# A change to a kernel

A Trainium2 kernel in raw Bass. Each change is traced through the code before it is run; then its result is given, and at the end why.

## The inputs

From the reference program:

~~~python
D_MODEL = 1024
BATCH = 1
SEQ = 256
DEPTH = 1
PLE_DIM = 256
MLA_HEADS = 8
QK_NOPE_DIM = 64
QK_ROPE_DIM = 32
V_HEAD_DIM = 64
Q_LORA_RANK = 384
KV_LORA_RANK = 256
ROPE_THETA = 10000.0
Q_BLOCK = 128
CONV_CHANNELS = 512
CONV_WIDTH = 31
MLA_WIDTH = MLA_HEADS * V_HEAD_DIM
D_MIX = MLA_WIDTH + CONV_CHANNELS
IN_PROJ_DIM = Q_LORA_RANK + KV_LORA_RANK + QK_ROPE_DIM + 2 * CONV_CHANNELS
D_FF = 2816
FFN_CONV_WIDTH = 3
NORM_EPS = 1e-6
DEPTH_2 = 2
CHUNK = 64
N_META = 16
DIFF_HEADS = 4
DIFF_HEAD_DIM = 64
DIFF_V_DIM = 2 * DIFF_HEAD_DIM
FOX_HEADS = 8
FOX_HEAD_DIM = 64
DIFF_QK_W = DIFF_HEADS * 2 * DIFF_HEAD_DIM
DIFF_V_W = DIFF_HEADS * DIFF_V_DIM
FOX_W = FOX_HEADS * FOX_HEAD_DIM
EVEN_IN_W = 2 * DIFF_QK_W + DIFF_V_W + 3 * FOX_W + FOX_HEADS
EVEN_MIX_W = DIFF_V_W + FOX_W
RET_HEADS = 4
RET_QK_DIM = D_MODEL // RET_HEADS
RET_V_DIM = 2 * RET_QK_DIM
RET_QK_W = RET_HEADS * RET_QK_DIM
RET_V_W = RET_HEADS * RET_V_DIM
RET_IN_W = 2 * RET_QK_W + 2 * RET_V_W
def setup_inputs(seed=0):
    out = dict(first_inputs(seed))
    for name, value in second_inputs(seed + 1).items():
        if name != "x":
            out[name + "_2"] = value
    return out
def setup_inputs(seed=0):
    import zlib
    import numpy as np
    out = dict(_drawn_inputs(seed))
    spreads = {}
    factors = {'g_q_a': 4.571,
     'g_kv_a': 3.035,
     'conv_b': 3.192,
     'conv_ln_b': 17.382,
     'ffn_dw_b': 8.0,
     'g_ple': 3.215,
     'diff_lambda_2': 5.55,
     'diff_subln_g_2': 35.53,
     'conv_ln_g': 2.726}
    for name, (base, spread) in spreads.items():
        noise = np.random.default_rng([zlib.crc32(name.encode()), seed]).standard_normal(out[name].shape)
        drawn = base * np.exp(spread * noise) if base else spread * noise
        out[name] = __import__('jax').numpy.asarray(drawn.astype(out[name].dtype))
    for name, factor in factors.items():
        out[name] = (out[name] * factor).astype(out[name].dtype)
    return out
~~~

## The kernel

This version passes the check below. Parts that the changes do not touch are left out, as marked.

~~~python
from contextlib import ExitStack
import numpy as np
import concourse.bass as bass
from concourse import mybir
F32 = mybir.dt.float32
F32R = mybir.dt.float32r
I32 = mybir.dt.int32
ALU = mybir.AluOpType
ACT = mybir.ActivationFunctionType
P = 128
D = 1024
KD = D // P
N1 = 256
META = 16
N2 = N1 + META
HEADS, NOPE, ROPE, VDIM = 8, 64, 32, 64
QHEAD = NOPE + ROPE
QLORA, KVLORA = 384, 256
CONV_C, TAPS = 512, 31
CT = CONV_C // P
# ... lines 21 to 24 left out
PLE = 256
# ... lines 26 to 38 left out
CH = 2048
UNITS1 = [(t, hd) for t in (1, 0) for hd in range(HEADS)]
T1_LAG, V1_LAG, N1_LAG = 2, 3, 4
XS, WS = 320, CH + 64
# ... lines 43 to 100 left out
def wait(eng, sem, value):
    if not isinstance(value, int) or value > 0:
        eng.wait_ge(sem, value)
# ... lines 104 to 117 left out
def w_half(w, c, s):
    if c in BY_TURNS:
        odd = w[:, c % 2, :].rearrange("p (a n) -> p a n", a=2)[:, :, 512 * s:512 * s + 512]
        return odd.rearrange("p a (k n) -> p k a n", k=2)
    return w[:, c % 2, w_begin(c) + 1024 * s:w_begin(c) + 1024 * s + 1024]
def raw_half(raw, c, s):
    src = raw[:, c % 2, 1024 * s:1024 * s + 1024]
    return src.rearrange("p (k a n) -> p k a n", k=2, a=2) if c in BY_TURNS else src
# ... lines 126 to 129 left out
def build(nc, a, out):
    with ExitStack() as ctx:
        def sb(name, shape, dt=F32):
            return ctx.enter_context(nc.sbuf_tensor(name, shape, dt))
        def sem(name):
            return ctx.enter_context(nc.semaphore(name))
        raw = sb("raw", [P, 2, CH])
        whi = sb("whi", [P, 2, WS], F32R)
        wlo = sb("wlo", [P, 2, WS], F32R)
# ... lines 139 to 148 left out
        sq = sb("sq", [P, 2, N2])
# ... lines 150 to 154 left out
        rstd = sb("rstd", [P, 3, N2])
        lnv = sb("lnv", [P, N2])
        mu = sb("mu", [P, N2])
        musq = sb("musq", [P, N2])
        var = sb("var", [P, N2])
        ta = sb("ta", [P, 2, N2])
        tb = sb("tb", [P, 2, N2])
        b_col = sb("b_col", [P, 4])
        ra = sb("ra", [P, 4, N2])
        fa = sb("fa", [P, 4, N2])
        ident = sb("ident", [P, P])
        ones = sb("ones", [P, P])
        eye = sb("eye", [P, 32])
        ones_row = sb("ones_row", [8, N2])
        eps = sb("eps", [P, 3])
# ... lines 170 to 175 stand in the diff
        wf = sb("wf", [P, KD, 8])
        wf_split = sb("wf_split", [P, KD, 40], F32R)
        f_bias = sb("f_bias", [8, 1])
        small = sb("small", [P, 64, 4])
        sb("x_pad", [P, -nc.sbuf_base % 512 // 4])
        f0_at = nc.sbuf_base + 4 * META
        xh_mem = sb("xh", [P, KD, XS], F32R)
        xl_mem = sb("xl", [P, KD, XS], F32R)
        xh, xl = xh_mem[:, :, 0:N2], xl_mem[:, :, 0:N2]
        xoh, xol = xh_mem[:, :, META:META + N2], xl_mem[:, :, META:META + N2]
        x1h, x1l = short_rows(xh_mem, KD, META), short_rows(xl_mem, KD, META)
# ... lines 187 to 198 left out
        xt = m1("xt", [P, 2, D])
        qt = nc.alloc_sbuf_tensor_at("qt", [P, HEADS, N1], F32, offset=arena0)
        rows_at = m1.at
        g_rows = m1("g_rows", [KD, P])
# ... lines 203 to 205 left out
        pt = ra[:, 2:4, 0:PLE]
# ... lines 207 to 220 left out
        pos_i = m1("pos_i", [P, N1], I32)
        ang = m1("ang", [P, 4, N1])
        turn = m1("turn", [P, 5])
# ... lines 224 to 260 left out
        ks = e1("ks", [P, 16, N2], F32R)
# ... lines 262 to 271 left out
        s2, oa = ta, rw
# ... lines 273 to 289 left out
        gains_at = f0_at - 4 * META
        gains = nc.alloc_sbuf_tensor_at("gains", [P, 2, D], F32, offset=gains_at)
        tok = nc.alloc_sbuf_tensor_at("tok", [P, 2, D], F32, offset=gains_at + 4 * KD * XS)
        spread, moments = acc1[:, 0:48].rearrange("p (t n) -> p t n", t=2), acc1[:, 64:68].rearrange("p (t n) -> p t n", t=2)
        log_var, inv_dev = (acc2[:, 2 * n:2 * n + 2] for n in range(2))
        for area in (m1, f1):
            assert area.at <= nc.sbuf_usable_end, (area.at, nc.sbuf_usable_end)
        for area in (e1, r1, r2):
# ... lines 298 to 303 stand in the diff
        raw_landed = [sem("raw_landed0"), sem("raw_landed1")]
        w_hi_ready, w_lo_ready = sem("w_hi_ready"), sem("w_lo_ready")
        mm_done = sem("mm_done")
        first_in, far_in, gates_in, near_in, small_in, const_in, pos_in = sem("first_in"), sem("far_in"), sem("gates_in"), sem("near_in"), sem("small_in"), sem("const_in"), sem("pos_in")
        set_up, cols_t, cols_ready = sem("set_up"), sem("cols_t"), sem("cols_ready")
        xt_done, meta_done, meta_ready, pt_done, p_hi, p_ready = sem("xt_done"), sem("meta_done"), sem("meta_ready"), sem("pt_done"), sem("p_hi"), sem("p_ready")
        tile_ready, sq_ready, acc_ready, stat_ready, rstd_ready = sem("tile_ready"), sem("sq_ready"), sem("acc_ready"), sem("stat_ready"), sem("rstd_ready")
        mu_ready, var_ready, sub_ready, norm_ready, hn_ready, post_ready, h_ready = (sem(n) for n in ("mu_ready", "var_ready", "sub_ready", "norm_ready", "hn_ready", "post_ready", "h_ready"))
        gb_hi, raw_sub, raw_out, raw_ready = sem("gb_hi"), sem("raw_sub"), sem("raw_out"), sem("raw_ready")
        xh_ready, x_ready = sem("xh_ready"), sem("x_ready")
        dve_chain, act_chain = sem("dve_chain"), sem("act_chain")
        ang_ready, trig_ready = sem("ang_ready"), sem("trig_ready")
        g_scaled, g_sig, conv_in_ready = sem("g_scaled"), sem("g_sig"), sem("conv_in_ready")
        e_late, e_first = sem("e_late"), sem("e_first")
# ... lines 318 to 324 stand in the diff
        s_done, max_ready, p_exp, p_sum, t_done, pT_ready, pv_done, o_norm, ot1_done, o_hi, o_ready = (sem(n) for n in ("s_done", "max_ready", "p_exp", "p_sum", "t_done", "pT_ready", "pv_done", "o_norm", "ot1_done", "o_hi", "o_ready"))
        u_s_done, u_max, u_exp, u_alone, u_pn, u_t_done, u_pT, u_pv, u_out, u_fhi, u_flo = (sem(n) for n in ("u_s_done", "u_max", "u_exp", "u_alone", "u_pn", "u_t_done", "u_pT", "u_pv", "u_out", "u_fhi", "u_flo"))
        gv_scaled, t0_ready, t1_ready, taps_ready, ge_ready, f_mul, f_hi, f_ready = (sem(n) for n in ("gv_scaled", "t0_ready", "t1_ready", "taps_ready", "ge_ready", "f_mul", "f_hi", "f_ready"))
        sig_ready = sem("sig_ready")
        gate_in, gate_hi, gate_lo = sem("gate_in"), sem("gate_hi"), sem("gate_lo")
        qk_hi, q_twice, qk_ready, even_v_out, even_v_turned, ve_ready, fb_done, fz_ready, fl_ready = (sem(n) for n in ("qk_hi", "q_twice", "qk_ready", "even_v_out", "even_v_turned", "ve_ready", "fb_done", "fz_ready", "fl_ready"))
# ... lines 331 to 337 stand in the diff
        rqk_ready, rv_ready, rs_done, rs_ready, ro_done, ro_ready, rsq_ready, rstat, r_rstd_ready, ron_ready = (sem(n) for n in ("rqk_ready", "rv_ready", "rs_done", "rs_ready", "ro_done", "ro_ready", "rsq_ready", "rstat", "r_rstd_ready", "ron_ready"))
        silu2_ready, y_mul, y_hi, y_ready = (sem(n) for n in ("silu2_ready", "y_mul", "y_hi", "y_ready"))
        h_turned, last_done, out_ready, stored = (sem(n) for n in ("h_turned", "last_done", "out_ready", "stored"))
# ... lines 341 to 344 left out
        def f32(ap):
            return ap.bitcast(F32)
        S_X, S_MIX, S_PRE, S_E, S_FFN, S_LN = 0, 1, 2, 3, 4, 5
# ... lines 348 to 354 stand in the diff
            at_k = slice(D * k, D * k + D)
            return (to[:, slot, at_k].rearrange("p (s h c) -> p s h c", s=2, h=HEADS),
                    src[:, slot, at_k].rearrange("p (h s c) -> p s h c", s=2, h=HEADS))
# ... lines 358 to 360 left out
        HALF_A, HALF_B = slice(0, D // 2), slice(D // 2, D)
        B_LAST = slice(3 * D // 4, D)
# ... lines 363 to 376 left out
        def taps_done(m):
            return -(-max(0, TS * (m + 1) - TAPS_BEFORE) // TAPS_BESIDE)
# ... lines 379 to 386 stand in the diff
                    sp.dma_start(dst, src).then_inc(raw_landed[slot], 16)
            def view(slot, kt, n):
                return raw[:, slot, 0:kt * n].rearrange("p (k n) -> p k n", k=kt)
            def rows(w, kt):
                return w.rearrange("(k p) n -> p k n", k=kt)
            def columns(c, slot, w, kt, col, n=256):
                half = (kt + 1) // 2
                d, s = view(slot, kt, n), rows(w, kt)[:, :, at(col, n)]
                load(c, slot, (d[:, 0:half], s[:, 0:half]), (d[:, half:kt], s[:, half:kt]))
            def loop(name, count, w, kt):
                c = C0[name]
                def turn(i):
# ... lines 399 to 401 left out
            def deep(name, w, depth):
# ... lines 403 to 405 left out
                def turn(i):
# ... lines 407 to 410 left out
                repeat(sp, 2, turn)
            w_in = a["w_in"][0]
            o3 = QLORA + KVLORA + ROPE
            for j in range(3):
                c = C0["qkv_in"] + j
# ... lines 416 to 423 stand in the diff
                else:
                    columns(c, c % 2, w_in, KD, 256 * j, 256 if j < 2 else o3 - 512)
                if j == 1:
                    for rows_of, to, starts_at in ((ROWS2, rows2, R2AT), (ROWS1, rows1, R1AT)):
                        for name, n in rows_of:
                            src = a[name]
                            src = src.rearrange({2: "a (t c) -> (a t) c", 3: "a b (t c) -> (a b t) c"}[len(src.shape)], c=P)
                            sp.dma_start(to[starts_at[name]:starts_at[name] + n, :], src).then_inc(small_in, 16)
                    sp.wait_ge(set_up, 8)
                    for j in range(TG):
                        taps = a["conv_w"][0][j:TAPS:TG, :].rearrange("i (g c) -> i g c", c=32)
# ... lines 435 to 443 stand in the diff
                load(c, c % 2, (d[:, :, 0:P], s[:, :, o3 + P * m:o3 + P * m + P]),
                     (d[:, :, P:2 * P], s[:, :, o3 + CONV_C + P * m:o3 + CONV_C + P * m + P]))
            def shifted(n, groups):
                sp.wait_ge(conv_in_ready, 2 * n + 2)
                for g in groups:
                    for j in range(TG):
                        sp.dma_start(taps_in[32 * j:32 * j + 32, 2 * n:2 * n + 2, g, :],
# ... lines 451 to 462 left out
            def gate_up(i):
                for u in range(2):
                    c = C0["gate_up"] + u
                    d, col = view(c % 2, KD, 256), at(P * (2 * i + u), P)
# ... lines 467 to 502 left out
        def _(pool):
# ... lines 504 to 511 left out
            def sums(n, values=None, cols=slice(0, N1), step=1):
                for k in range(0, SUMMED[n], step):
                    pool.wait_ge(sq_ready, KD * n + k + 1)
                    if k == 0:
                        wait(pool, stat_ready, n)
                        if values is not None:
                            nc.gpsimd.tensor_copy(acc1[:, cols], values[:, k, cols])
                        nc.gpsimd.tensor_copy(acc2[:, cols], sq[:, k % 2, cols]).then_inc(acc_ready, 1)
                    else:
                        pool.wait_ge(acc_ready, ACC0[n] + k)
# ... lines 522 to 528 stand in the diff
                pool.wait_ge(g_sig, m + 1)
                nc.gpsimd.tensor_tensor(conv_in[:, m, TAPS - 1:TAPS - 1 + N1], ta[:, m % 2, 0:N1], ra[:, m % 2, 0:N1], ALU.mult)\
                    .then_inc(conv_in_ready, 1)
            pool.wait_ge(conv_in_ready, CT)
            pool.wait_ge(krope_mul, 1)
            nc.gpsimd.tensor_copy(kt_[NOPE:P, :, :], rope_t[NOPE:P, 0, :].unsqueeze(1).broadcast_to([P - NOPE, HEADS, N1])).then_inc(krope_ready, 1)
            pool.wait_ge(krope_ready, 1)
            pool.wait_ge(csq_ready, 2)
            pool.wait_ge(conv_out, 2)
            nc.gpsimd.tensor_tensor(acc1[:, 0:N1], cv[:, 0, :], cv[:, 1, :], ALU.add)
            nc.gpsimd.tensor_tensor(acc2[:, 0:N1], sq6[:, 0, :], sq6[:, 1, :], ALU.add).then_inc(conv_acc, 1)
            pool.wait_ge(csq_ready, 3)
            pool.wait_ge(conv_out, 3)
# ... lines 542 to 642 left out
            nc.gpsimd.tensor_tensor(fgs[32:40, :], fg[:, 0, :], f32(fgs[0:8, :]), ALU.subtract).then_inc(cum_lo, 1)
# ... lines 644 to 647 left out
            for hd in range(4):
                nc.gpsimd.tensor_tensor(oasq[:, hd, :], oa[:, hd, :], oa[:, hd, :], ALU.mult).then_inc(oasq_ready, 1)
            def forget_low(j):
                for k in (2 * j, 2 * j + 1):
                    pool.wait_ge(u_fhi, k + 1)
                    nc.gpsimd.tensor_tensor(xol[:, 4 + k, :], of[:, k, :], f32(xoh[:, 4 + k, :]), ALU.subtract).then_inc(u_flo, 1)
# ... lines 654 to 667 stand in the diff
                    pool.wait_ge(f_hi, base + m + 1)
                    nc.gpsimd.tensor_tensor(lo[:, at(m), :], fa[:, slot, cols], f32(hi[:, at(m), :]), ALU.subtract).then_inc(f_ready, 1)
                def turn(i):
# ... lines 671 to 708 left out
        def _(act):
            chain = Count()
            def link(ins):
                ins.then_inc(act_chain, 1)
                act.wait_ge(act_chain, chain.up())
# ... lines 714 to 719 left out
            def split_at(c, halves=(0, 1)):
                if c < CHUNKS:
                    split_hi(c % 2, c // 2, CHUNK_END[c - 2] if c >= 2 else 0, halves)
# ... lines 723 to 746 left out
            def squares(n, k, src, cols=slice(0, N1), done=None):
                act.wait_ge(*((mm_done, done) if done else (e_copied, 1) if n == S_E and k < 2 else (e_late, k // 2) if n == S_E else (tile_ready, TILES[n] + k + 1)))
                wait(act, acc_ready, ACC0[n] + min(k - 1, SUMMED[n]))
                A(sq[:, k % 2, cols], src, ACT.Square).then_inc(sq_ready, 1)
            def rms(n, width=N1):
                act.wait_ge(stat_ready, n + 1)
                link(A(lnv[:, 0:width], ps[4][:, 0:width], ACT.Ln, bias=eps[:, 0:1], scale=1.0 / D))
                A(rstd[:, n % 3, 0:width], lnv[:, 0:width], ACT.Exp, scale=-0.5).then_inc(rstd_ready, 1)
            def layer_stats(n, j, cols):
# ... lines 756 to 758 left out
                A(musq[:, cols], mu[:, cols], ACT.Square).then_inc(mu_ready, 1)
                act.wait_ge(var_ready, j + 1)
                link(A(lnv[:, cols], var[:, cols], ACT.Ln, bias=eps[:, 1:2]))
                A(rstd[:, n % 3, cols], lnv[:, cols], ACT.Exp, scale=-0.5).then_inc(rstd_ready, 1)
            def layer_apply(j, k, cols, dst=None):
                g, b = (col1[:, at(R1AT[name] + KD * j + k)] for name in ("ln_g_2", "ln_b_2"))
                act.wait_ge(norm_ready, KD * j + k + 1)
                A(h[:, at(k), cols], y[:, at(k), cols], ACT.Identity, bias=b, scale=g).then_inc(hn_ready, 1)
                if dst is not None:
                    A(dst[:, at(k), cols], y[:, at(k), cols], ACT.Identity, bias=b, scale=g).then_inc(xh_ready, 1)
            def raw_columns(j):
                for n, name in enumerate(("ln_g_2", "ln_b_2")):
# ... lines 771 to 795 stand in the diff
                    if t < 5:
                        act.wait_ge(qkv_ready, t + 1)
                        A(sq6[:, t, :], qkv[:, t, :], ACT.Square).then_inc(sq6_ready, 1)
                if j == 0:
                    act.wait_ge(lam_sum, 2)
                    A(lam_s[:, 2:4], lam_s[:, 0:2], ACT.Exp).then_inc(lam_exp, 1)
                else:
                    split_at(C0["qkv_in"] + j + 2)
            split_at(C0["conv_in"] + 2)
            for j, width in enumerate((QLORA, KVLORA)):
                act.wait_ge(lstat_ready, j + 1)
                wait(act, lrstd_ready, j)
# ... lines 808 to 842 left out
            for i in range(LOOP1):
# ... lines 844 to 849 left out
                if i < 16:
                    w = P * (UNITS1[i][0] + 1)
                    act.wait_ge(max_ready, i + 1)
                    wait(act, t_done, i - 3)
                    A(p1[:, i % 4, 0:w], s1[:, i % 2, 0:w], ACT.Exp, bias=small[:, i, 1:2], scale=-1.0,
                      accum_out=small[:, i, 2:3]).then_inc(p_exp, 1)
# ... lines 856 to 862 left out
                if i == CSTAT_AT + 1:
                    act.wait_ge(cstat_ready, 1)
# ... lines 865 to 871 stand in the diff
                    n = HI1_AT.index(i)
                    first, last, t = O_TILES[n]
                    act.wait_ge(ot1_done, n + 1)
                    A(x1h[:, first:last, P * t:P * t + P], ps[O_BANK[n]][:, P * first:P * last].rearrange("p (k n) -> p k n", n=P), ACT.Copy).then_inc(o_hi, 1)
                if i == 17:
                    nc.scalar.preload_act_table(ACT.Silu)
# ... lines 878 to 884 stand in the diff
                        A(x1h[:, 4 + m, :], sq6[:, m, :], ACT.Copy).then_inc(c_hi, 1)
            nc.scalar.preload_act_table_set("natural_log_exp_and_others")
            act.wait_ge(w_hi_ready, 2 * (C0["mix_out"] + 2))
            def e_out(j):
                act.wait_ge(mm_done, E0["ple"] + j + 1)
                for m in range(2):
                    ins = A(e[:, 2 * j + m, :], ps[e_bank(j) + m][:, 0:N1], ACT.Copy)
# ... lines 892 to 1021 left out
            def even_unit(i, between=None):
                forget_gates(i)
                diff_norm(i - NORM)
                def exponential():
                    if i < len(UNITS):
# ... lines 1027 to 1034 left out
                        A(p2[i % P2][0:n, 0:w], s2[0:n, i % 2, 0:w], ACT.Exp, bias=small[0:n, i, 1:2], scale=-1.0,
                          accum_out=small[0:n, i, 2:3]).then_inc(u_exp, 1)
# ... lines 1037 to 1096 left out
            def ffn_up(name, base, j, cols, hi):
                def turn(i):
# ... lines 1099 to 1186 left out
        def _(dve):
            V = nc.vector
            chain = Count()
            def link(ins):
                ins.then_inc(dve_chain, 1)
                dve.wait_ge(dve_chain, chain.up())
# ... lines 1193 to 1196 left out
            def split_at(c, halves=(0, 1)):
                if c == C0["gate_up"]:
                    split_aside(c, fw_hi, fw_lo, halves)
                elif c < CHUNKS:
                    split_lo(c, c % 2, halves)
# ... lines 1202 to 1219 left out
            def split_heads_at(c, ks):
                slot = c % 2
                for k in ks:
                    dve.wait_ge(w_hi_ready, 2 * c + k + 1)
                    to, src = by_kind(wlo, raw, slot, k)
                    V.tensor_tensor(to, src, f32(by_kind(whi, raw, slot, k)[0]), ALU.subtract).then_inc(w_lo_ready, 1)
# ... lines 1226 to 1228 left out
            def x_low(done, k, src, gain=None, dst=(x1h, x1l), cols=None):
                hi, lo = (v[:, at(k), cols or slice(0, src.shape[-1])] for v in dst)
                dve.wait_ge(xh_ready, done + k + 1)
                if gain is None:
                    V.tensor_tensor(lo, src, f32(hi), ALU.subtract).then_inc(x_ready, 1)
                else:
# ... lines 1235 to 1249 stand in the diff
            p_1 = 6.28125
            p_2 = float(np.float32(np.floor((two_pi - p_1) * 2 ** 21) / 2 ** 21))
            p_3 = float(np.float32(two_pi - p_1 - p_2))
            magic = 1.5 * 2 ** 23
            def angle():
                dve.wait_ge(pos_in, 48)
                link(V.tensor_copy(ang[R, 0, :], pos_i[R, :]))
                link(V.tensor_scalar(ang[R, 0, :], ang[R, 0, :], turn[R, 0:1], None, ALU.mult))
# ... lines 1258 to 1266 left out
            def columns_out():
# ... lines 1268 to 1270 left out
                V.tensor_copy(cw[:, :], ps[7][:, P:2 * P]).then_inc(cols_ready, 1)
# ... lines 1272 to 1275 left out
                V.tensor_copy(h[:, :, 0:META], ps[5][:, 0:KD * META].rearrange("p (k n) -> p k n", k=KD)).then_inc(meta_ready, 1)
            r_x = rstd[:, S_X % 3, 0:N1]
            split_rope_at(C0["qkv_in"] + 2, KD, P + ROPE, KD // 2)
            dve.wait_ge(rstd_ready, 1)
            for j in range(3):
                p = P0["qkv_in"] + j
                dve.wait_ge(mm_done, E0["qkv_in"] + j + 1)
                for m in range(2):
# ... lines 1284 to 1289 stand in the diff
                    (angle if j == 1 else angle_rest)()
            def conv_input(m, between=None):
                p = P0["conv_in"] + m
                dve.wait_ge(mm_done, E0["conv_in"] + m + 1)
                wait(dve, conv_in_ready, m - 1)
# ... lines 1295 to 1311 left out
            def query_rope(j):
                pair = [P - NOPE, 2, N1]
# ... lines 1314 to 1344 left out
            for i in range(LOOP1):
# ... lines 1346 to 1366 left out
                    split_aside(C0["ple"], pw_hi, pw_lo, (PLE_LO_AT.index(i),))
                if i in MIX_LO_AT:
                    n = MIX_LO_AT.index(i)
# ... lines 1370 to 1376 stand in the diff
                    dve.wait_ge(c_mid, m + 1)
                    V.tensor_tensor(cv[:, m, :], cv[:, m, :], musq[:, 0:N1], ALU.mult).then_inc(cn_ready, 1)
                if i == FIRST_E_AT[-1] + 1:
                    dve.wait_ge(e_first, 1)
                    V.tensor_copy(e[:, 0:2, :], ps[6][:, :].rearrange("p (k n) -> p k n", k=2)).then_inc(e_copied, 1)
                if i in LO1_AT:
# ... lines 1383 to 1386 left out
                    V.tensor_tensor(lo, ps[O_BANK[n]][:, P * first:P * last].rearrange("p (k n) -> p k n", n=P), f32(hi), ALU.subtract).then_inc(o_ready, 1)
# ... lines 1388 to 1609 left out
            def ffn_up(name, base, j, cols):
                raw0 = base + (16 if j else 0)
                def turn(i):
# ... lines 1613 to 1744 left out
        def _(pe):
            T = nc.tensor
            rows_x, rows_q, rows_o, rows_e, rows_r, rows_f = (xh, xl), (qxh, qxl), (xoh, xol), (xeh, xel), (xrh, xrl), (f0h, f0l)
            rows_x1, rows_f1, rows_g1 = (x1h, x1l), (f1h, f1l), (g1h, g1l)
            def three(dst, w, x, first, last):
                T.matmul(dst, w[0], x[0], start=first, stop=False)
                T.matmul(dst, w[0], x[1], start=False, stop=False)
                return T.matmul(dst, w[1], x[0], start=False, stop=last)
            def tile(c, at0, n):
                slot, at0 = c % 2, tile_at(c, at0)
                return whi[:, slot, at0:at0 + n], wlo[:, slot, at0:at0 + n]
            def product(c, slot, outs, x, at_x, cols, kt=KD, k0=0, first=True, last=True, ready=None, order=None, half_at=None, beside=None):
                order = order or range(kt)
                halves = 0
                for n, k in enumerate(order):
                    half = 1 if k < (half_at or CH // 2 // cols) else 2
                    if half > halves:
                        pe.wait_ge(w_lo_ready, 2 * c + half)
                        halves = half
                    if ready is not None:
                        ready(k0 + k)
                    for dst, col, m in outs:
                        ins = three(dst, tile(c, k * cols + col, m), [v[:, k0 + k, at_x] for v in x],
                                    first and n == 0, last and n == kt - 1)
                    if beside is not None and n == SUMS_AT:
                        beside()
                return ins
            def pair(name, u, width):
                b = 2 * ((P0[name] + u) % 2)
                return [(ps[b + m][:, 0:width], P * m, P) for m in range(2)]
            def x_from(base):
                return lambda k: pe.wait_ge(x_ready, base + k + 1)
            def f_from(base):
                return lambda k: pe.wait_ge(f_ready, base + k + 1)
            def outputs(name, turns, at_x, x, ready, free, per_pair, behind=None, first=0, beside=None):
                def turn(i):
                    for u in range(2):
# ... lines 1782 to 1784 left out
                        product(C0[name] + j, (C0[name] + u) % 2, pair(name, u, size(at_x)), x, at_x, 256,
                                ready=ready if start else None, beside=beside if u == 1 and is_first(i) else None).then_inc(mm_done, 1)
# ... lines 1787 to 1800 left out
            def stat(n, cols=None):
                pe.wait_ge(acc_ready, ACC0[n] + SUMMED[n])
                rest = range(SUMMED[n], KD)
                at_x = cols or TOK1
                sums = [(ps[5], acc1, lambda k: y[:, k, cols])] if cols is not None else []
                sums.append((ps[4], acc2, lambda k: sq[:, k % 2, at_x]))
                for bank, total, _ in sums:
                    ins = T.matmul(bank[:, 0:size(at_x)], ones[:, :], total[:, at_x], start=True, stop=not rest)
                for k in rest:
                    pe.wait_ge(sq_ready, KD * n + k + 1)
                    for bank, _, tiles in sums:
                        ins = T.matmul(bank[:, 0:size(at_x)], ones[:, :], tiles(k), start=False, stop=k == KD - 1)
                ins.then_inc(stat_ready, 1)
            TOK1 = slice(0, N1)
            def warm(n, bank=3):
                for _ in range(n):
                    T.matmul(ps[bank][:, 0:P], ones[:, :], ones[:, :], start=True, stop=True)
            pe.wait_ge(set_up, 1)
# ... lines 1819 to 1835 stand in the diff
                    for g in range(TG):
                        at0 = P + TS * (TG * m + g)
                        ins = T.transpose(ps[7][:, at0:at0 + TS], cw_rows[:, TG * m + g, :, :].rearrange("i j c -> i (j c)"), ident[0:TS, 0:TS])
                ins.then_inc(cols_t, 1)
                for k in range(KD):
                    ins = T.transpose(ps[5][:, META * k:META * k + META], meta_rows[:, P * k:P * k + P], ident[0:META, 0:META])
                ins.then_inc(meta_done, 1)
            def late_rows():
                pe.wait_ge(pos_in, 48)
                pe.wait_ge(meta_ready, 1)
                for kt in range(2):
                    for t in range(2):
                        ins = T.transpose(ps[5][:, N1 * kt + P * t:N1 * kt + P * t + P], pt[:, t, P * kt:P * kt + P], ident[:, :])
                ins.then_inc(pt_done, 1)
            for j in range(3):
                c = C0["qkv_in"] + j
                if j == 2:
                    pe.wait_ge(qkv_ready, 2)
# ... lines 1854 to 1873 stand in the diff
                        ins = T.matmul(ps[6 + j][:, 0:N1], ones[:, :], sq6[:, t, :], start=n == 0, stop=n == (2, 1)[j])
                        if n == (2, 1)[j]:
                            ins.then_inc(lstat_ready, 1)
            late_rows()
            for j in range(4):
# ... lines 1879 to 1884 left out
                outs = [(dst, 2 * P * (j % 2) + col, P) for dst, col, _ in pair("q", j, N1)]
                product(c, c % 2, outs, rows_q, TOK1, 4 * P, kt=3, ready=x_from(X_QKV) if j == 0 else None).then_inc(mm_done, 1)
# ... lines 1887 to 1900 left out
            for j in range(2):
                pe.wait_ge(q_ready, 3 + j)
                pe.wait_ge(qrope_ready, 3 + j)
                outs = pair("kv", j, N1)
# ... lines 1905 to 1941 left out
            for i in range(LOOP1):
# ... lines 1943 to 1952 left out
                if V1_LAG <= i < 16 + V1_LAG:
# ... lines 1954 to 1956 left out
                    wait(pe, o_norm, u - 1)
# ... lines 1958 to 1961 left out
                if i == CSTAT_AT + 1:
                    for n, x in enumerate((acc1, acc2)):
                        pe.wait_ge(conv_acc, 3 + n)
                        ins = T.matmul(ps[6][:, N1 * n:N1 * n + N1], ones[:, :], x[:, 0:N1], start=True, stop=True)
                    ins.then_inc(cstat_ready, 1)
                if i % 2 == 0:
                    conv_taps(TAPS_BEFORE + TAPS_BESIDE * i, TAPS_BEFORE + TAPS_BESIDE * (i + 2))
# ... lines 1969 to 1975 stand in the diff
                        ins.then_inc(e_first, 1)
                if i == 18:
                    pe.wait_ge(max_ready, 16)
                    mix(0, 0, 1, first=True)
                if i in TURN1_AT:
# ... lines 1981 to 1983 left out
                    pe.wait_ge(conv_out, CT)
                    wait(pe, o_ready, n)
# ... lines 1986 to 2052 left out
            for j in range(4):
                pe.wait_ge(gv_scaled, FT - 1 + j) if j < 2 else pe.wait_ge(tile_ready, TILES[S_FFN] + 2 * j - 2)
                for q, kt in enumerate(kts):
                    c = C0["down"] + 3 * j + q
                    product(c, c % 2, pair("down", j, N1), rows_f1, TOK1, 256, kt=kt, k0=8 * q, first=q == 0, last=q == 2,
                            ready=f_from(0) if j == 0 else None,
# ... lines 2059 to 2102 left out
            def even_unit(i, between=None):
# ... lines 2104 to 2123 left out
                if i >= V_LAG and i - V_LAG in ORDER:
# ... lines 2125 to 2133 left out
                    dst = ps[bank][:, c0:c0 + nq]
# ... lines 2135 to 2153 left out
            for c in range(8):
# ... lines 2155 to 2157 left out
                for n, ins in enumerate(qkv_products(chunk, chunk % 2, 2 * (c % 2), rows_e)):
                    if n + 1 == steps:
                        ins.then_inc(mm_done, 1)
                    for k, i in enumerate(WITH[c]):
                        if n + 1 == steps * (k + 1) // len(WITH[c]):
                            if k == TURN_AT and c - 1 in VALUE_CHUNKS:
# ... lines 2164 to 2170 stand in the diff
                    if (k, m) == (4, 0):
                        pe.wait_ge(u_max, 46)
                        pe.wait_ge(oarstd, 4)
                        pe.wait_ge(w_lo_ready, 2 * c + 2)
                    if m == 0:
                        even_mix(k)
                    dst, col, n = pair("even_out", 0, N2)[m]
                    three(dst, tile(c, 256 * k + col, n), [v[:, k, ALL] for v in rows_o], k == 4, False)
# ... lines 2179 to 2189 left out
            def raw(cols):
# ... lines 2191 to 2271 left out
            def last_down(j, k, tokens, c0=0, cols=512, apart=None):
                kt, half = 4 * (j % 8) + k, j // 8
                w = tile(C0["ffn_down1"] + j, 512 * k + c0, cols)
                for t in tokens:
                    dst, at_t = ps[2 * ((P0["ffn_down1"] + half) % 2) + t][:, c0:c0 + cols], slice(P * t, P * t + P)
                    first = kt == 0
                    if apart is not None:
                        dst, first = apart, (j, k) == (14, 0)
# ... lines 2280 to 2311 left out
def constants():
    c = {"c_ident": np.eye(P)}
    c["c_eye"] = np.tile(np.eye(32), (TG, 1))
    row, col = np.arange(P)[:, None], np.arange(P)[None, :]
# ... lines 2316 to 2323 left out
        for hd in range(4):
# ... lines 2325 to 2329 left out
        for hd in range(4):
# ... lines 2331 to 2334 left out
    turn = np.zeros((2 * ROPE, 5))
# ... lines 2336 to 2352 left out
~~~

## The check

Each version is built for the chip and then run in the instruction-level simulator with its race detector on. The run must end, and the outputs must be finite and agree with the reference within bounds. A version can fail by a data race, a semaphore race, a deadlock, NaN or inf, wrong values, a read of memory that it has not written, or a refusal by the build. The simulator fills memory that was never written with NaN and refuses most reads of bytes that still belong to an earlier tile.

## Change 1, to the kernel above

~~~diff
--- before.py
+++ after.py
@@ -170,6 +170,7 @@
         g_col = sb("g_col", [P, KD])
         col1 = sb("col1", [P, R1N])
         col2 = sb("col2", [P, R2N])
+        x_squares = sb("x_squares", [P, 2])
         lam_rows = sb("lam_rows", [1, 4 * 64])
         lam_s = sb("lam_s", [1, 8])
         neg_lam = sb("neg_lam", [P, 1])
@@ -298,6 +299,13 @@
             assert area.at <= xr_at, (area.at, xr_at)
         ps_all = ctx.enter_context(nc.psum_tensor("ps", [P, 8, 512], F32))
         ps = [ps_all[:, b, :] for b in range(8)]
+        def x_turned(k):
+            return ps[4 + k // 2][:, N1 * (k % 2):N1 * (k % 2) + N1]
+        def first_quarter(w, q):
+            return w[:, 0, :].rearrange("p (a n) -> p a n", a=2)[:, :, 256 * q:256 * q + 256]
+        def raw_quarter(q):
+            return raw[:, 0, 512 * q:512 * q + 512].rearrange("p (a n) -> p a n", a=2)
+        x_rms, squares_diag = ps[0][:, N1:2 * N1], sq[:, :, 0:P]
         def both(name, u):
             b = 2 * ((P0[name] + u) % 2)
             return ps_all[:, b:b + 2, 0:N1]
@@ -318,7 +326,8 @@
         e_copied, e_ready = sem("e_copied"), sem("e_ready")
         diag_ready, conv_pe, krope_mul = sem("diag_ready"), sem("conv_pe"), sem("krope_mul")
         taps_landed, conv_acc, c_mid = [sem("taps_landed0"), sem("taps_landed1")], sem("conv_acc"), sem("c_mid")
-        conv_out, csq_ready, cstat_ready, cvar_ready, cnorm_ready = sem("conv_out"), sem("csq_ready"), sem("cstat_ready"), sem("cvar_ready"), sem("cnorm_ready")
+        conv_out, csq_ready, cstat_ready, cnorm_ready = sem("conv_out"), sem("csq_ready"), sem("cstat_ready"), sem("cnorm_ready")
+        second_in, first_hi = sem("second_in"), sem("first_hi")
         cn_ready, silu_ready, c_hi, c_ready = sem("cn_ready"), sem("silu_ready"), sem("c_hi"), sem("c_ready")
         qkv_ready, sq6_ready, lstat_ready, lrstd_ready, ln_ready, krope_ready = sem("qkv_ready"), sem("sq6_ready"), sem("lstat_ready"), sem("lrstd_ready"), sem("ln_ready"), sem("krope_ready")
         q_ready, qrope_ready, k_ready, v_ready = sem("q_ready"), sem("qrope_ready"), sem("k_ready"), sem("v_ready")
@@ -331,7 +340,7 @@
         wf_ready = sem("wf_ready")
         rows_set, cum_ready, cum_hi, cum_lo = (sem(n) for n in ("rows_set", "cum_ready", "cum_hi", "cum_lo"))
         lam_sum, lam_exp, lam_one, lam_done = (sem(n) for n in ("lam_sum", "lam_exp", "lam_one", "lam_done"))
-        oasq_ready, oastat, oarstd, oan, oa_hi, oa_lo = (sem(n) for n in ("oasq_ready", "oastat", "oarstd", "oan", "oa_hi", "oa_lo"))
+        oasq_ready, oastat, oarstd, oan, oa_split = (sem(n) for n in ("oasq_ready", "oastat", "oarstd", "oan", "oa_split"))
         relu_ready = sem("relu_ready")
         rsum_ready = sem("rsum_ready")
         vt_ready, vt_done = sem("vt_ready"), sem("vt_done")
@@ -348,7 +357,7 @@
         TILES = {S_X: 0, S_MIX: KD, S_PRE: 2 * KD, S_FFN: 3 * KD}
         TILES.update({S_LN + j: (4 + j) * KD for j in range(4)})
         X_A, X_QKV, X_FFN, X_PLE, X_B, X_LN0, X_LN1, X_RET, X_LN2 = 0, 8, 13, 21, 29, 37, 45, 53, 61
-        SUMMED = {n: KD - 2 if n in (S_X, S_MIX, S_FFN, S_LN + 3) else KD for n in range(S_LN + 4)}
+        SUMMED = {n: 0 if n == S_X else KD - 2 if n in (S_MIX, S_FFN, S_LN + 3) else KD for n in range(S_LN + 4)}
         ACC0 = {n: sum(SUMMED[m] for m in range(n)) for n in SUMMED}
         ALL, LAST = slice(0, N2), slice(META, N2)
         def by_kind(to, src, slot, k):
@@ -379,8 +388,6 @@
         block = ctx.enter_context(nc.Block())
         @block.sync
         def _(sp):
-            sp.dma_start(ident[:], a["c_ident"]).then_inc(near_in, 16)
-            sp.dma_start(g_rows[:], a["g_mix_pre"].rearrange("a (t c) -> (a t) c", c=P)).then_inc(near_in, 16)
             def load(c, slot, first, second):
                 wait(sp, w_lo_ready, 2 * (c - 1))
                 for dst, src in (first, second):
@@ -416,8 +423,9 @@
                 if j == 0:
                     d, s = view(0, KD, 256), rows(w_in, KD)[:, :, 0:256]
                     x_rows = a["x"][0].rearrange("(t p) n -> p t n", p=P)
+                    sp.dma_start(d[:, 0:2], s[:, 0:2]).then_inc(first_in, 16)
                     sp.dma_start(xt[:, :, 0:D // 2], x_rows[:, :, 0:D // 2]).then_inc(near_in, 16)
-                    sp.dma_start(d[:, 0:4], s[:, 0:4]).then_inc(first_in, 16)
+                    sp.dma_start(d[:, 2:4], s[:, 2:4]).then_inc(second_in, 16)
                     sp.dma_start(xt[:, :, D // 2:D], x_rows[:, :, D // 2:D]).then_inc(far_in, 16)
                     sp.dma_start(d[:, 4:6], s[:, 4:6]).then_inc(raw_landed[0], 16)
                     sp.dma_start(d[:, 6:8], s[:, 6:8]).then_inc(raw_landed[0], 16)
@@ -435,9 +443,9 @@
                         sp.dma_start(cw_rows[0:taps.shape[0], :, j, :], taps).then_inc(small_in, 16)
                     sp.dma_start(meta_rows[:], a["meta_tokens_2"]).then_inc(small_in, 16)
                     sp.dma_start(lam_rows[:], a["diff_lambda_2"].rearrange("a b c -> a (b c)")).then_inc(small_in, 16)
-                    sp.dma_start(pt, a["p"][0, 0].rearrange("(t p) n -> p t n", p=P)).then_inc(pos_in, 16)
-                    sp.dma_start(pos_i[NOPE:P, :], a["positions"].broadcast_to([2 * ROPE, N1])).then_inc(pos_in, 16)
-                    sp.dma_start(turn[NOPE:P, :], a["c_turn"]).then_inc(pos_in, 16)
+            sp.dma_start(pt, a["p"][0, 0].rearrange("(t p) n -> p t n", p=P)).then_inc(pos_in, 16)
+            sp.dma_start(pos_i[NOPE:P, :], a["positions"].broadcast_to([2 * ROPE, N1])).then_inc(pos_in, 16)
+            sp.dma_start(turn[NOPE:P, :], a["c_turn"]).then_inc(pos_in, 16)
             for m in range(CT):
                 c = C0["conv_in"] + m
                 d, s = view(c % 2, KD, 256), rows(w_in, KD)
@@ -522,7 +530,7 @@
                         if values is not None:
                             nc.gpsimd.tensor_tensor(acc1[:, cols], acc1[:, cols], values[:, k, cols], ALU.add)
                         nc.gpsimd.tensor_tensor(acc2[:, cols], acc2[:, cols], sq[:, k % 2, cols], ALU.add).then_inc(acc_ready, 1)
-            sums(S_X)
+            pool.wait_ge(stat_ready, S_X + 1)
             pool.dma_start(eye[:], a["c_eye"]).then_inc(const_in, 16)
             pool.dma_start(mask1[:], a["c_mask1"]).then_inc(const_in, 16)
             for m in range(CT):
@@ -654,14 +662,14 @@
             pool.wait_ge(mm_done, CHUNK_END[C0["even_v0"] + 7])
             for hd in range(4):
                 pool.wait_ge(oan, hd + 1)
-                nc.gpsimd.tensor_copy(xoh[:, hd, :], oa[:, hd, :]).then_inc(oa_hi, 1)
+                nc.gpsimd.tensor_copy(xoh[:, hd, :], oa[:, hd, :]).then_inc(oa_split, 1)
             pool.wait_ge(u_out, 24)
             for k in range(2):
                 nc.gpsimd.tensor_copy(xoh[:, 4 + k, :], of[:, k, :]).then_inc(u_fhi, 1)
             forget_low(0)
             for hd in range(4):
-                pool.wait_ge(oa_hi, hd + 1)
-                nc.gpsimd.tensor_tensor(xol[:, hd, :], oa[:, hd, :], f32(xoh[:, hd, :]), ALU.subtract).then_inc(oa_lo, 1)
+                pool.wait_ge(oa_split, 2 * hd + 1)
+                nc.gpsimd.tensor_tensor(xol[:, hd, :], oa[:, hd, :], f32(xoh[:, hd, :]), ALU.subtract).then_inc(oa_split, 1)
             forget_low(1)
             def hidden(base, cols, hi, lo):
                 def low(m, slot):
@@ -771,25 +779,36 @@
                     r0 = R1AT[name] + KD * j
                     ins = A(xrh[:, :, N2 + n], col1[:, r0:r0 + KD], ACT.Copy)
                 ins.then_inc(gb_hi, 1)
+            nc.scalar.dma_start(ident[:], a["c_ident"]).then_inc(near_in, 16)
+            nc.scalar.dma_start(g_rows[:], a["g_mix_pre"].rearrange("a (t c) -> (a t) c", c=P)).then_inc(near_in, 16)
             nc.scalar.preload_act_table_set("natural_log_exp_and_others")
             act.wait_ge(set_up, 8)
+            def first_high(q):
+                return A(first_quarter(whi, q), raw_quarter(q), ACT.Copy)
+            def x_high(k):
+                act.wait_ge(xt_done, k // 2 + 1)
+                A(x1h[:, k, :], x_turned(k), ACT.Copy, scale=g_col[:, k:k + 1]).then_inc(xh_ready, 1)
+            act.wait_ge(first_in, 16)
+            first_high(0).then_inc(first_hi, 1)
             act.wait_ge(cols_ready, 1)
-            for k in range(KD):
-                act.wait_ge(tile_ready, k + 1)
-                A(x1h[:, k, :], h[:, k, META:], ACT.Copy, scale=g_col[:, k:k + 1]).then_inc(xh_ready, 1)
-                if k == 1:
-                    act.wait_ge(first_in, 16)
-                    A(w_half(whi, 0, 0), raw_half(raw, 0, 0), ACT.Copy).then_inc(w_hi_ready, 1)
-                if k == 4:
-                    split_at(0, (1,))
-                if 1 <= k < KD - 1:
-                    squares(S_X, k - 1, h[:, k - 1, META:])
-            split_at(1, (0,))
-            for k in (KD - 2, KD - 1):
-                squares(S_X, k, h[:, k, META:])
-            split_at(1, (1,))
+            x_high(0)
+            x_high(1)
+            act.wait_ge(second_in, 16)
+            first_high(1).then_inc(w_hi_ready, 1)
+            for k in range(2, 6):
+                x_high(k)
+            act.wait_ge(raw_landed[0], 32)
+            first_high(2)
+            x_high(6)
+            first_high(3).then_inc(w_hi_ready, 1)
+            x_high(7)
+            split_at(1)
+            for t in range(2):
+                A(xt[:, t, :], xt[:, t, :], ACT.Square, accum_out=x_squares[:, t:t + 1]).then_inc(sq_ready, KD // 2)
             split_rope_at(C0["qkv_in"] + 2, KD, P + ROPE, KD // 2)
-            rms(S_X)
+            act.wait_ge(stat_ready, S_X + 1)
+            link(A(lnv[:, 0:N1], x_rms, ACT.Ln, bias=eps[:, 0:1], scale=1.0 / D))
+            A(rstd[:, S_X % 3, 0:N1], lnv[:, 0:N1], ACT.Exp, scale=-0.5).then_inc(rstd_ready, 1)
             for j in range(3):
                 for m in range(2):
                     t = 2 * j + m
@@ -865,7 +884,7 @@
                     link(A(mu[:, 0:N1], ps[6][:, 0:N1], ACT.Copy, scale=1.0 / CONV_C))
                     A(musq[:, 0:N1], mu[:, 0:N1], ACT.Square).then_inc(cnorm_ready, 1)
                 if i == CSTAT_AT + 3:
-                    act.wait_ge(cvar_ready, 1)
+                    act.wait_ge(cn_ready, 1)
                     link(A(lnv[:, 0:N1], var[:, 0:N1], ACT.Ln, bias=eps[:, 0:1]))
                     A(musq[:, 0:N1], lnv[:, 0:N1], ACT.Exp, scale=-0.5).then_inc(cnorm_ready, 1)
                 if i in HI1_AT:
@@ -878,7 +897,7 @@
                 if i in (18, 19):
                     pair = ((0, 1), (2, 3))[i - 18]
                     for m in pair:
-                        act.wait_ge(cn_ready, m + 1) if m < 2 else act.wait_ge(c_mid, CT + m - 1)
+                        act.wait_ge(cn_ready, m + 2) if m < 2 else act.wait_ge(c_mid, CT + m - 1)
                         A(sq6[:, m, :], cv[:, m, :], ACT.Silu, bias=c2("conv_ln_b", m), scale=c2("conv_ln_g", m)).then_inc(silu_ready, 1)
                     for m in pair:
                         act.wait_ge(silu_ready, m + 1)
@@ -1235,15 +1254,33 @@
                     V.scalar_tensor_tensor(lo, src, gain, f32(hi), ALU.mult, ALU.subtract).then_inc(x_ready, 1)
             dve.wait_ge(cols_t, 1)
             V.tensor_copy(g_col[:, :], ps[0][:, 0:KD]).then_inc(cols_ready, 1)
-            for k in range(KD):
-                dve.wait_ge(xt_done, k + 1)
-                V.tensor_copy(h[:, k, META:], ps[4 + k % 4][:, 0:N1]).then_inc(tile_ready, 1)
-                if k >= 1:
-                    x_low(X_A, k - 1, h[:, k - 1, META:], g_col[:, k - 1:k])
-                if k in (2, 5):
-                    split_at(0, (k // 5,))
-            x_low(X_A, KD - 1, h[:, KD - 1, META:], g_col[:, KD - 1:KD])
+            def first_low(q):
+                return V.tensor_tensor(first_quarter(wlo, q), raw_quarter(q), f32(first_quarter(whi, q)), ALU.subtract)
+            def x_lows(ks):
+                for k in ks:
+                    dve.wait_ge(xh_ready, X_A + k // 2 * 2 + 2)
+                    x_low(X_A, k, x_turned(k), g_col[:, k:k + 1])
+            def keep(b):
+                V.tensor_copy(h[:, 2 * b:2 * b + 2, META:], ps[4 + b].rearrange("p (a n) -> p a n", a=2)).then_inc(tile_ready, 2)
+            dve.wait_ge(first_hi, 1)
+            first_low(0)
+            x_lows((0, 1))
+            dve.wait_ge(w_hi_ready, 1)
+            first_low(1).then_inc(w_lo_ready, 1)
+            x_lows((2, 3, 4))
+            dve.wait_ge(xh_ready, X_A + 7)
+            first_low(2)
+            x_lows((5, 6))
+            dve.wait_ge(w_hi_ready, 2)
+            first_low(3).then_inc(w_lo_ready, 1)
+            x_lows((7,))
             split_at(1)
+            keep(1)
+            keep(3)
+            dve.wait_ge(sq_ready, KD)
+            for t in range(2):
+                ins = V.tensor_scalar(squares_diag[:, t, :], ident[:, :], x_squares[:, t:t + 1], None, ALU.mult)
+            ins.then_inc(cols_ready, 1)
             R = slice(NOPE, P)
             trig = ang[R, 3, :]
             two_pi = 2 * np.pi
@@ -1284,6 +1321,8 @@
                     rows = R if 2 * j + m == 5 else slice(0, P)
                     V.tensor_tensor(qkv[rows, 2 * j + m, :], ps[2 * (p % 2) + m][rows, 0:N1], r_x[rows], ALU.mult).then_inc(qkv_ready, 1)
                 if j == 0:
+                    keep(0)
+                    keep(2)
                     columns_out()
                 else:
                     split_at(C0["qkv_in"] + j + 2)
@@ -1370,7 +1409,7 @@
                     split_at(C0["mix_out"] + n // 2, (n % 2,))
                 if i == CSTAT_AT + 2:
                     dve.wait_ge(cnorm_ready, 1)
-                    V.scalar_tensor_tensor(var[:, 0:N1], ps[6][:, N1:2 * N1], 1.0 / CONV_C, musq[:, 0:N1], ALU.mult, ALU.subtract).then_inc(cvar_ready, 1)
+                    V.scalar_tensor_tensor(var[:, 0:N1], ps[6][:, N1:2 * N1], 1.0 / CONV_C, musq[:, 0:N1], ALU.mult, ALU.subtract).then_inc(cn_ready, 1)
                 if i in (CSTAT_AT + 4, CSTAT_AT + 6):
                     dve.wait_ge(cnorm_ready, 2)
                     m = (i - CSTAT_AT - 4) // 2
@@ -1819,17 +1858,26 @@
             warm(10)
             pe.wait_ge(near_in, 48)
             T.transpose(ps[0][:, 0:KD], g_rows[:, :], ident[0:KD, 0:KD]).then_inc(cols_t, 1)
-            for k in range(KD):
-                if k == KD // 2:
-                    pe.wait_ge(far_in, 16)
-                wait(pe, tile_ready, k - 3)
-                for t in range(2):
-                    ins = T.transpose(ps[4 + k % 4][:, P * t:P * t + P], xt[:, t, P * k:P * k + P], ident[:, :])
-                ins.then_inc(xt_done, 1)
-                warm(1)
+            def turn_in(ks):
+                for k in ks:
+                    for t in range(2):
+                        ins = T.transpose(x_turned(k)[:, P * t:P * t + P], xt[:, t, P * k:P * k + P], ident[:, :])
+                    if k % 2 == 1:
+                        ins.then_inc(xt_done, 1)
+            def first_chunk(ks):
+                outs = pair("qkv_in", 0, N1)
+                for k in ks:
+                    wait(pe, w_lo_ready, {2: 1, 6: 2}.get(k, 0))
+                    pe.wait_ge(x_ready, X_A + (6 if k == 4 else k + 1))
+                    for dst, col, m in outs:
+                        ins = three(dst, tile(0, 256 * k + col, m), [v[:, k, TOK1] for v in rows_x1], k == 0, k == KD - 1)
+                return ins
+            turn_in(range(0, 4))
+            warm(2)
             pe.wait_ge(cols_ready, 1)
             def others():
                 pe.wait_ge(small_in, 16 * (len(ROWS2) + len(ROWS1) + 6))
+                pe.wait_ge(tile_ready, 4)
                 T.transpose(ps[7][:, 0:R2N], rows2[:, :], ident[0:R2N, 0:R2N])
                 T.transpose(ps[7][:, 2 * P:2 * P + R1N], rows1[:, :], ident[0:R1N, 0:R1N])
                 for m in range(CT):
@@ -1854,20 +1902,27 @@
                 outs = pair("qkv_in", j, N1)
                 if j == 2:
                     outs[1] = (outs[1][0], NOPE, P)
-                if j == 1:
+                if j == 0:
+                    first_chunk((0, 1))
+                    pe.wait_ge(far_in, 16)
+                    turn_in(range(4, KD))
+                    first_chunk(range(2, KD)).then_inc(mm_done, 1)
+                elif j == 1:
                     product(c, c % 2, outs, rows_x1, TOK1, 256, kt=KD // 2, order=range(KD // 2), last=False)
-                    pe.wait_ge(tile_ready, KD)
-                    stat(S_X)
+                    pe.wait_ge(cols_ready, 2)
+                    for t in range(2):
+                        ins = T.matmul(x_rms[:, P * t:P * t + P], ones[:, :], squares_diag[:, t, :], start=True, stop=True)
+                    ins.then_inc(stat_ready, 1)
                     product(c, c % 2, outs, rows_x1, TOK1, 256, kt=KD // 2, order=range(KD // 2, KD), first=False).then_inc(mm_done, 1)
                     others()
                 else:
-                    product(c, c % 2, outs, rows_x1, TOK1, 256 if j < 2 else P + 2 * ROPE,
-                            ready=x_from(X_A) if j == 0 else None, half_at=KD // 2).then_inc(mm_done, 1)
+                    product(c, c % 2, outs, rows_x1, TOK1, P + 2 * ROPE, half_at=KD // 2).then_inc(mm_done, 1)
             for m in range(CT):
                 pe.wait_ge(qkv_ready, 4 + 2 * m) if m < 2 else pe.wait_ge(g_scaled, m - 1)
                 product(C0["conv_in"] + m, (C0["conv_in"] + m) % 2, pair("conv_in", m, N1), rows_x1, TOK1, 256).then_inc(mm_done, 1)
                 if m == 0:
-                    pe.wait_ge(cols_ready, 3)
+                    pe.wait_ge(cols_ready, 4)
+                    pe.wait_ge(tile_ready, KD)
                     for t in range(5):
                         j, n = (0, t) if t < 3 else (1, t - 3)
                         pe.wait_ge(sq6_ready, t + 1)
@@ -1969,7 +2024,7 @@
                 if i in FIRST_E_AT:
                     n = FIRST_E_AT.index(i)
                     if n == 0:
-                        pe.wait_ge(cvar_ready, 1)
+                        pe.wait_ge(cn_ready, 1)
                         pe.wait_ge(w_lo_ready, 2 * (C0["ple"] + 1))
                     ins = e_product(0, ps[6][:, N1 * (n // 2):N1 * (n // 2) + N1], n // 2, (n % 2,))
                     if n == 3:
@@ -2164,7 +2219,7 @@
                                 even_value_turn(c - 1)
                             even_unit(i)
             def even_mix(k):
-                pe.wait_ge(oa_lo, k + 1) if k < 4 else pe.wait_ge(u_flo, k - 3)
+                pe.wait_ge(oa_split, 2 * k + 2) if k < 4 else pe.wait_ge(u_flo, k - 3)
             def mix_early(tiles):
                 c = C0["even_out"]
                 for k, m in tiles:
~~~

### Trace

**Step 1. Hunks in order.**
- `x_squares` [P,2] is added in SBUF.
- `x_turned(k)` is half of bank 4 + k//2. `x_rms` is bank 0 columns 256:512, and `squares_diag` lies in `sq`.
- `cvar_ready` goes. `second_in` and `first_hi` come.
- `oa_hi` and `oa_lo` merge into `oa_split`.
- `SUMMED[S_X]` becomes 0, which shifts ACC0.
- SP: the ident and g_rows loads move to ACT, the first weight load is cut in two, and the pt/pos/turn loads move after the j loop.
- Pool: `sums(S_X)` becomes a wait on stat_ready.
- Pool: both oa loops increment `oa_split`.
- ACT: new prologue with quarter splits, squares of xt and a direct rms. The cn_ready counts move by one.
- DVE: new prologue with `keep`, the diagonal, and var incrementing cn_ready.
- PE: `turn_in`, `first_chunk`, the statistics matmul and new waits. `even_mix` waits `oa_split >= 2k+2`.

**Step 2. First loads.** near_in reaches 48 from ident, g_rows and the first xt half. Before that PE only warms bank 3. `turn_in(range(0,4))` reads xt columns 0:512, exactly that half, and k=4..7 follow `far_in` 16. Quarters 0 and 1 follow first_in and second_in. Quarters 2 and 3 follow raw_landed[0] >= 32, two DMAs of 16, so the full count is required.

**Step 3. Quarter layout.** Raw quarter q is 512 elements, tiles 2q and 2q+1, placed at (a, 256q). `w_half` maps raw (k, a, n) to a-half, 512s+256k+n, so q=2s+k agrees, given chunk 0 in BY_TURNS; that set is left out.

**Step 4. Turned banks.** Can ACT and DVE meet in one bank? ACT reads k after xt_done k//2+1, incremented after both tiles of a bank. DVE's `x_lows` waits xh_ready at k//2*2+2: k=0 waits 2, k=4 waits 6, k=7 waits 8. ACT has then left the bank. PE meanwhile writes banks 0 and 1 for k=0,1, then 6 and 7, later 0 and 1 again. They never share one.

**Step 5. first_chunk operands.** k=0: x_ready 1 comes after `first_low(0)` on the strict FIFO DVE queue. k=2: w_lo_ready 1 covers quarter 1. k=4: x_ready 6 comes from x_low(5), after `first_low(2)`. k=6: w_lo_ready 2 covers quarter 3. `first_low(2)` needs `first_high(2)`; xh_ready 7 is x_high(6), issued after it on ACT. No operand is early. There is no cycle either: PE's k=0,1 need only tiles from `turn_in(0..3)`, and DVE's k=4 needs `turn_in(4..7)`, which follows PE's k=1.

**Step 6. Statistics.** ACT squares xt in place after x_high(7), hence after xt_done 4, so PE has finished reading it. sq_ready gets 4+4=8. DVE waits 8, multiplies ident by x_squares, and cols_ready becomes 2. PE writes bank 0 columns 256:512. `start=True` clears bits, not data, and chunk 0's sums are complete. DVE does not read bank 0 again until rstd_ready 1, which follows ACT's read. All-ones times diagonal gives each token's sum on every partition, scaled by 1/D.

**Step 7. Bank reuse.** `keep(1)` and `keep(3)` bring tile_ready to 4 and free banks 5 and 7, which `others()` writes after that wait. keep(0) and keep(2) bring 8, and the sq6 sums wait KD. columns_out supplied two of the former three cols_ready counts, so 4 is right. Pool's acc_ready starts at zero for S_MIX, and ACC0[S_MIX]=0 fits.

**Step 8. cn_ready.** DVE increments for var (1), then for m=0 and 1 (2, 3). ACT waits 1 for var and m+2 for cv; the first e product waits 1. All increments come from one queue, so each count names one event.

**Step 9. oa_split on Pool.** Increments in program order:
- The first loop copies `xoh[:, hd, :]` for hd=0..3: values 1, 2, 3, 4.
- Then u_out 24, two `u_fhi` copies and `forget_low(0)`.
- The second loop waits 2hd+1 = 1, 3, 5, 7 and increments to 5, 6, 7, 8.

The waits can be met: hd=2 needs 5 (after low 0), hd=3 needs 7 (after low 2). There is no deadlock, and each high half is complete before its subtraction.

**Step 10. oa_split on PE.** Does 2k+2 mean low k is finished? That numbering fits alternating high, low, high, low, but the loops are not interleaved.
- k=0 waits 2, met by the second high copy; low 0 gives 5.
- k=1 waits 4, met by the fourth high copy; low 1 gives 6.
- k=2 waits 6, met by low 1; low 2 gives 7.
- k=3 waits 8, correct.

The old `oa_lo >= k+1` named low k.

**Step 11. Does another wait cover it?** PE's consumer is `three(dst, tile(...), [v[:, k, ALL] for v in rows_o], ...)`, with rows_o = (xoh, xol), so it reads `xol[:, 0, :]`. Tile (4,0) opens the group (`start` is `k == 4`) and waits u_max 46, oarstd 4, w_lo_ready and u_flo 1. oarstd precedes the high copies. u_flo 1 and 2 come from `forget_low(0)`, ahead of every oa low on Pool. Only u_flo 3 and 4, in `forget_low(1)`, come after the lows. The tile lists given to `mix_early` are left out; if 6 preceded 0 the gap would be hidden. Pool places the lows between forget_low(0) and forget_low(1), which fits an order of 4, 5, 0..3, then 6, 7. Under it, PE's k=0 read and Pool's subtraction into `xol[:, 0, :]` have no edge between them.

**Step 12. Kind.** All increments come from Pool in its order, so the wait itself is met by a determined one. What fails is the ordering of the SBUF bytes: a write by Pool against a read by PE. Earlier contents of xol are other finite data, so without a detector this could be wrong numbers. With the detector, the unordered pair is met first.

**Step 13. Weighing.** The prologue, bank reuse and cn_ready renumbering close on printed lines. The merged oa_split does not: its thresholds assume interleaved increments while Pool emits four highs first. The forecast is a data race on xol tiles 0 to 2 in the even mix. The remaining doubt is the omitted tile order.

Verdict before the run: it fails with a data race (chance of passing: 5 in 100).

### Result

The version failed with a data race.

~~~text
RaceCondition: Single-core race (core 0)
READ(xl) without proper synchronization with prior op WRITE(xl) which is Pool instruction #179, but this READ is only synchronized with Pool instructions through #178.
Prior Instruction I-1087 :  PL TensorTensor wait:S[oa_split]>=1 out=[dt.float32r@xl_set+16:[[2560, 128], [1, 272]]] in=[dt.float32@e_mem_set:[[2048, 128], [1, 272]], dt.float32@xh_set+16:[[2560, 128], [1, 272]]] op=AluOpType.subtract  update:S[oa_split]++1
Current Instruction I-10811 :  PE Matmult out=[dt.float32@ps_set:[[4096, 128], [1, 272]]] in=[dt.float32r@xl_set+16:[[2560, 128], [1, 272]], dt.float32r@whi_set:[[4224, 128], [1, 128]]] start_tensor_calc=False stop_tensor_calc=False tile_size=(128, 128) tile_position=(0, 0) 
~~~

## Trying a fix

Step 10 found it: `oa_split >= 2` admits PE's I-10811 to xl tile 0, which Pool's I-1087, #179, waiting on `oa_split >= 1`, still writes; PE is ordered only through #178. Low k makes the count k + 5. Pool's `2 * hd + 1` carries the same slip; high hd makes hd + 1.

~~~diff
--- before.py
+++ after.py
@@ -669,5 +669,5 @@
             forget_low(0)
             for hd in range(4):
-                pool.wait_ge(oa_split, 2 * hd + 1)
+                pool.wait_ge(oa_split, hd + 1)
                 nc.gpsimd.tensor_tensor(xol[:, hd, :], oa[:, hd, :], f32(xoh[:, hd, :]), ALU.subtract).then_inc(oa_split, 1)
             forget_low(1)
@@ -2220,5 +2220,5 @@
                             even_unit(i)
             def even_mix(k):
-                pe.wait_ge(oa_split, 2 * k + 2) if k < 4 else pe.wait_ge(u_flo, k - 3)
+                pe.wait_ge(oa_split, k + 5) if k < 4 else pe.wait_ge(u_flo, k - 3)
             def mix_early(tiles):
                 c = C0["even_out"]
~~~

PE now waits for 5, 6, 7 and 8, the counts after lows 0 to 3, and Pool for 1 to 4, its own highs. Eight increments reach 8, so every wait can be met, and the order of events is that of the former two semaphores. The merge stays. What remains is a second fault behind the even mix, or a left-out use of `oa_split`; both look unlikely, since the later printed lines are unchanged. Chance of passing: 93 in 100.

The patched version passed the check.

The run confirms that the two new thresholds together satisfy the check; the patched version was not run on a chip. The patch cures the fault: PE waits for the increment of the low half it reads. It gives up no part of the change, and the semaphores stay merged. The Pool hunk was not tested alone; its old waits could be met and already covered their own highs, so the run does not show that it was needed. No further place to mend shows in the printed lines.

## Why change 1 failed

A wait on a merged semaphore has to ask for at least the count that the wanted event itself makes, in the producer's real order, and for a count that can still be reached. Pool issues every high copy before any low subtraction, so 2k + 2 names low k only for k = 3. Before the change the separate `oa_lo`, waited at k + 1, protected the read.

The Trainium skill's overview of the architecture says that engines synchronize only through semaphores, so on a chip PE could multiply stale `xol` data (not run).

The trace in hindsight. Steps 10 and 11 decided it and hold: the first set the thresholds beside Pool's increments, the second ruled out the `u_flo` wait as cover. Step 11 inferred the tile order 4, 5, 0 to 3 from Pool's program, since the list is left out. The message supports it, because an order that stops just before the low of tile 0 excludes tile 6 having come first. It names tile 0 only; tiles 1 and 2 follow from the arithmetic (not run alone). Step 3 rested on `BY_TURNS` and step 7 on `columns_out`, both left out in whole or part. The patched version keeps the whole new prologue, so in the simulator those doubts close.

To carry over. When two semaphores are merged into one, list the producer's increments in its real program order and recompute every consumer's threshold from that list; a formula for alternating increments can be met before the wanted event if the producer runs them as two separate loops.
